# A change to a kernel

A Trainium2 kernel in raw Bass. Each change is traced through the code before it is run; then its result is given, and at the end why.

## The inputs

From the reference program:

~~~python
D_MODEL = 2048
BATCH = 1
SEQ = 256
DEPTH = 2
DEC_BATCH = 8
DEC_SEQ = 1
PAST_LEN = 2048
PAGE_SIZE = 128
N_A_LAYERS = DEPTH // 2
N_B_LAYERS = DEPTH - N_A_LAYERS
RMS_EPS = 1e-6
D_POOL = D_MODEL
POOL_WINDOWS = (2, 4, 8, 16)
N_POOL_GROUPS = len(POOL_WINDOWS)
POOL_GROUP_DIM = D_POOL // N_POOL_GROUPS
POOL_STATE = max(POOL_WINDOWS) - 1
HEAD_DIM = 128
DIL_PATTERNS = ((128, 1), (512, 4), (2048, 16))
N_DIL_GROUPS = len(DIL_PATTERNS)
HEADS_PER_GROUP = D_MODEL // 256
N_KV_HEADS = HEADS_PER_GROUP // 2
KV_DIM = N_KV_HEADS * HEAD_DIM
DIL_BLOCK = 128
MAX_WINDOW = max(w for w, _ in DIL_PATTERNS)
N_MEM = 256
MEM_HEADS = 4
MEM_HEAD_DIM = 128
MEM_DIM = MEM_HEADS * MEM_HEAD_DIM
D_FF = -(-8 * D_MODEL // (3 * 256)) * 256
kernel_name = 'yoco_pool_dilated_mem_decoder_step'
~~~

The reference program's inputs, by name, type and shape:

~~~text
x_prompt: float32 [1, 256, 2048]
x_sample: float32 [8, 1, 2048]
mem_prompt: float32 [1, 256, 2048]
state_pool: float32 [1, 8, 15, 2048]
cache_win_k: float32 [8, 2048, 4, 128]
cache_win_v: float32 [8, 2048, 4, 128]
cache_mem_k: float32 [2, 8, 256, 4, 128]
cache_mem_v: float32 [2, 8, 256, 4, 128]
norm_mix: float32 [2, 2048]
norm_mem_q: float32 [2, 2048]
norm_mem_kv: float32 [2, 2048]
norm_ffn: float32 [2, 2048]
pool_w_in: float32 [1, 2048, 2048]
pool_w_group: float32 [1, 4, 512, 512]
pool_scale: float32 [1, 2048]
pool_w_out: float32 [1, 2048, 2048]
norm_kv: float32 [2048]
w_k_shared: float32 [2048, 512]
w_v_shared: float32 [2048, 512]
dil_w_q: float32 [1, 2048, 3072]
dil_w_o: float32 [1, 1024, 2048]
mem_w_q: float32 [2, 2048, 512]
mem_w_k: float32 [2, 2048, 512]
mem_w_v: float32 [2, 2048, 512]
mem_w_o: float32 [2, 512, 2048]
ffn_w_gate: float32 [2, 2048, 5632]
ffn_w_up: float32 [2, 2048, 5632]
ffn_w_down: float32 [2, 5632, 2048]
norm_final: float32 [2048]
~~~

## The kernel

This version passes the check below. Parts that the changes do not touch are left out, as marked.

~~~python
from contextlib import ExitStack
import numpy as np
import concourse.bass as bass
from concourse import mybir
F32 = mybir.dt.float32
F32R = mybir.dt.float32r
ALU = mybir.AluOpType
ACT = mybir.ActivationFunctionType
AX = mybir.AxisListType
P = 128
D = 2048
DC = D // P
TP = 256
TS = 8
T = TP + TS
# ... lines 16 to 19 left out
KVH = 4
NG = 3
# ... lines 22 to 32 left out
GAIN = {"memkv": (0, 16), "mix": (32, 48), "memq": (64, 80), "ffn": (96, 112), "kv": (128,), "final": (144,),
        "scale": (160,)}
PHASES = [
# ... lines 36 to 43 left out
    ("dq", 24, 12), ("dk", 0, 16), ("do", 8, 8),
# ... lines 45 to 48 left out
N0, G0 = {}, {}
# ... lines 50 to 55 left out
TURN0, _t = {}, 0
for _name, _nb, _ni in PHASES:
    if _nb == 0:
        TURN0[_name] = _t
        _t += _ni
CACHED = [(("mem", 0), 7), (("mem", 1), 8), (("x", 0), 11), (("x", 1), 12), (("x", 2), 13), (("state", 0), 14)]
for _l in range(2):
    CACHED += [((f"mk{_l}", i), s) for i, s in enumerate((9, 10, 5, 9))]
    CACHED += [((f"mv{_l}", i), s) for i, s in enumerate((0, 1, 2, 9))]
    if _l == 0:
        CACHED += [(("dk", b), 15 + b) for b in range(TS)]
# ... lines 67 to 83 left out
SQ0 = {"memq0": 0, "ffn0": 1, "kv": 2, "memq1": 3, "ffn1": 4, "final": 5}
STAT = {"mem": 1, "mix0": 2, "memq0": 3, "ffn0": 4, "kv": 5, "memq1": 6, "ffn1": 7, "final": 8}
def trunk(nc, a, o):
    (y_p, y_s, pool_p, pool_s, wk_p, wv_p, k_s, v_s, mem_k_p, mem_v_p) = o
    ctx = ExitStack()
    with ctx:
        def sb(name, shape, dt=F32):
            return ctx.enter_context(nc.sbuf_tensor(name, shape, dt))
        def sem(name):
            return ctx.enter_context(nc.semaphore(name))
# ... lines 94 to 112 left out
        kv_flat = sb("kv_flat", [P, KVH * T + 2 * MEMD])
        KT = kv_flat[:, 0:KVH * T].rearrange("p (h t) -> p h t", h=KVH)
        V = kv_flat[:, KVH * T:KVH * T + 2 * MEMD].rearrange("p (c k) -> p c k", c=2)
        mask = sb("mask", [P, NG, 2 * P])
        ident = sb("ident", [P, P])
        ones = sb("ones", [P, P])
# ... lines 119 to 121 left out
        ssq = sb("ssq", [P, 2, T])
# ... lines 123 to 126 left out
        tmp = sb("tmp", [P, 2360])
        qd = att[:, 0:12 * T].rearrange("p (a g h t) -> p a g h t", a=2, g=NG, h=2)
        qm = att[:, 0:4 * T].rearrange("p (h t) -> p h t", h=NH_MEM)
        def KTb(b):
            home, at = ((att, 0), (kx, 0), (kx, 1548), (att, 1548))[b] if b < 4 else (xs_flat, (b - 4) * 1548)
            return home[:, at:at + 1548].rearrange("p (k j) -> p k j", k=12)
        def shared_rows(kind, b):
            late = (N0["do"] + 2) % NSPLIT, (N0["do"] + 3) % NSPLIT
            if kind == "dk":
# ... lines 136 to 140 left out
            return xs_flat[:, 4 * 1548:4 * 1548 + 1536] if b == 3 else KTb(b - 4).rearrange("p k j -> p (k j)")[:, 0:1536]
# ... lines 142 to 144 left out
        QzD = att[:, 3168:3936].rearrange("p (g b k h) -> p g b k h", g=NG, b=TS, k=KVH)
        QzM = att[:, 3936:4064].rearrange("p (b h c) -> p b h c", b=TS, h=NH_MEM)
        gateF = tmp[:, 0:2 * T].rearrange("p (m t) -> p m t", m=2)
        siluF = tmp[:, 2 * T:4 * T].rearrange("p (m t) -> p m t", m=2)
        upF = tmp[:, 4 * T:6 * T].rearrange("p (m t) -> p m t", m=2)
        UP = TP + 16
        U, Ta, Tb = (tmp[:, i * 2 * UP:(i + 1) * 2 * UP].rearrange("p (m t) -> p m t", m=2) for i in range(3))
        wsum = tmp[:, 6 * UP:6 * UP + 128].rearrange("p (m b) -> p m b", m=DC)
        ut = tmp[:, 6 * UP + 128:6 * UP + 128 + DC * 23].rearrange("p (m t) -> p m t", m=DC)
        usm = tmp[:, 2200:2216].rearrange("p (m b) -> p m b", m=2)
        us2 = tmp[:, 2216:2232].rearrange("p (m b) -> p m b", m=2)
        invc = tmp[:, 2232:2296].rearrange("p (g t) -> p g t", g=4)
        stage = att[:, 0:1024]
        stage2 = att[:, 1024:2048]
        stage_m = tmp[:, 0:1024]
        stage_u = kv_flat[:, 0:1024]
        zF = xs_flat[:, 0:16 * T].rearrange("p (j m t) -> p j m t", j=8, m=2)
        gain_rows = att[:, 2048:2304]
        VT = att[:, 2048:2048 + 4 * T].rearrange("p (h t) -> p h t", h=KVH)
        S = tmp[:, 0:1152]
        def scores_of(h):
            return (kx[:, 3096:3864], xs_flat[:, 7744:8128]) if h == NH - 1 else (S[:, 0:768], S[:, 768:1152])
        Pn = tmp[:, 1152:1536]
        PT = tmp[:, 1536:1920]
        Pm = tmp[:, 0:1024].rearrange("p (a q j) -> p a q j", a=2, q=2)
        PTm = tmp[:, 1024:1536].rearrange("p (k t) -> p k t", k=2)
        PsD = tmp[:, 0:774].rearrange("p (b g j) -> p b g j", b=2, g=NG)
        PsDf = tmp[:, 0:774].rearrange("p (b j) -> p b j", b=2)
        PTzD = tmp[:, 776:1544].rearrange("p (g b k h) -> p g b k h", g=NG, b=TS, k=KVH)
        PTzM = tmp[:, 1808:2064].rearrange("p (k b h c) -> p k b h c", k=2, b=TS, h=NH_MEM)
        Os = tmp[:, 1552:1808].rearrange("p (b d) -> p b d", b=2)
        Vrep = tmp[:, 2064:2320].rearrange("p (b d) -> p b d", b=2)
        std = sb("std", [P, T])
        stdc = sb("stdc", [P, 3])
        sq = sb("sq", [P, 2, T])
        Vsm = sq[0:TS, :, :].rearrange("p m t -> p (m t)")[:, 0:MEMD]
        sq_flat = sq[:, :, :].rearrange("p m t -> p (m t)")
        PsM = sq[:, :, 0:TP]
        acc = ctx.enter_context(nc.psum_tensor("acc", [P, 4, 512], F32))
        ab = ctx.enter_context(nc.psum_tensor("ab", [P, 4, 512], F32))
        ident_in, gains_in, mask_in = sem("ident_in"), sem("gains_in"), sem("mask_in")
        raw_in = [[sem(f"raw_in{i}_{half}") for half in range(2)] for i in range(NSPLIT)]
        hi_ready, lo_ready = sem("hi_ready"), sem("lo_ready")
        half_used = sem("half_used")
        turned = sem("turned")
        acc_free = sem("acc_free")
        high_ready, low_ready = sem("high_ready"), sem("low_ready")
        xs_ready = sem("xs_ready")
        xs_high = sem("xs_high")
        h_ready = sem("h_ready")
        stat_ready, std_ready = sem("stat_ready"), sem("std_ready")
        sq_ready, sq_added = sem("sq_ready"), sem("sq_added")
        xhi_ready, rows_summed, diag_ready = sem("xhi_ready"), sem("rows_summed"), sem("diag_ready")
        silu_ready = sem("silu_ready")
        zeros_ready = sem("zeros_ready")
        s_ready, s_free = sem("s_ready"), sem("s_free")
        nb_ready, e_ready, p_ready = sem("nb_ready"), sem("e_ready"), sem("p_ready")
# ... lines 202 to 207 stand in the diff
        cached_in = [sem(f"cached_in{i}") for i in range(31)]
        y_ready = sem("y_ready")
        y_out = [sem("y_out0"), sem("y_out1")]
        rms_ready = sem("rms_ready")
        y_stored = sem("y_stored")
        stored = [sem("stored0"), sem("stored1")]
        out_done = sem("out_done")
        side_turned, side_free = sem("side_turned"), sem("side_free")
        vs_done = sem("vs_done")
        vrep_in = sem("vrep_in")
# ... lines 218 to 229 left out
        def weight_source(n):
# ... lines 231 to 250 left out
            if name == "dq":
                hp, g = divmod(i // 2, NG)
# ... lines 253 to 265 left out
        def cached(key, j=0):
# ... lines 267 to 269 left out
            if key == ("x", 0):
                return tmp[:, 0:BLK]
# ... lines 272 to 280 left out
            if key == ("dk", 0):
                return (mKT[:, 0, 0:2, :], mKT[:, 0, 2:4, :])[j].rearrange("p h t -> p (h t)") if j < 2 else mV[:, 0, 0, :]
            return shared_rows(*key)[:, j * MEMD:(j + 1) * MEMD]
        def load_cached(eng, key):
# ... lines 285 to 302 left out
            else:
                src = a["cache_win_k" if kind == "dk" else "cache_win_v"][i].rearrange("t h d -> t (h d)")
# ... lines 305 to 309 left out
        def landed(eng, n, half, more=0):
# ... lines 311 to 326 left out
        def _(eng):
# ... lines 328 to 349 left out
            def cols(w, k0, nk, c):
# ... lines 351 to 360 left out
            while n < NBLOCKS:
                name = [p for p, nb, _ in PHASES if nb and N0[p] <= n][-1]
                if name in in_loop and n == N0[name]:
# ... lines 364 to 366 left out
                    if name[2] == "g":
                        loop_blocks(name, turns, per, lambda i, j: cols(
                            a["ffn_w_gate" if j < 2 else "ffn_w_up"][l], 8 * (j % 2), 8, i * 256 + f0 * P))
                    else:
                        loop_blocks(name, turns, per, lambda i, j: cols(
# ... lines 372 to 379 left out
            for c in range(3):
                dst, src = (y_p[0, c * P:(c + 1) * P, :], raw[:, c, :]) if c < 2 else (y_s[:, 0, :], att[0:TS, 0:D])
                for k in range(2):
                    eng.wait_ge(y_out[k], c + 1)
                    cols = slice(k * 1024, (k + 1) * 1024)
                    eng.dma_start(dst[:, cols], src[:, cols]).then_inc(y_stored, 16)
            eng.wait_ge(y_stored, 16 * 6)
        @block.scalar
        def _(eng):
# ... lines 389 to 398 left out
            def root(k, width=T, cols=0):
                eng.wait_ge(stat_ready, k)
                if width:
                    last = nc.scalar.activation(std[:, 0:width], ab[:, 3, 0:width], ACT.Sqrt, bias=eps[:, :], scale=1.0 / D)
                if cols:
                    last = nc.scalar.activation(stdc[:, 0:2], ab[:, 3, 300:302], ACT.Sqrt, bias=eps[:, :], scale=1.0 / D)
                if cols == 3:
# ... lines 406 to 414 left out
            def side_copy(k, out):
                eng.wait_ge(side_turned, k + 1)
                rows, width = out.shape
                nc.scalar.copy(out, ab[0:rows, 0:2, :].rearrange("p b c -> p (b c)")[:, 0:width]).then_inc(side_free, 1)
            def copy_item(g, out, in_):
                eng.wait_ge(acc_free, g)
                nc.scalar.copy(out, in_).then_inc(acc_free, 1)
            def gain_column(gen, m):
                return GAIN["kv"][0] + m if gen == "kv" else GAIN[gen[:-1]][int(gen[-1])] + m
            def squares(gen, j, g):
                q = SQ0[gen]
                eng.wait_ge(acc_free, g + 1)
                if j > 1 or j and q:
                    eng.wait_ge(sq_added, 7 * q + j - 1)
                nc.scalar.activation((sq if j else ssq)[:, :, :], x[:, 2 * j:2 * j + 2, :], ACT.Square).then_inc(sq_ready, 1)
            def high_tiles(gen, m0, g=None):
                if g is not None:
                    eng.wait_ge(acc_free, g + 1)
                for m in (m0, m0 + 1):
                    c = gain_column(gen, m)
                    nc.scalar.activation(xs[:, m, 0, :], x[:, m, :], ACT.Copy, scale=gains[:, c:c + 1]).then_inc(xs_high, 1)
                if g is not None:
                    squares(gen, m0 // 2, g)
            def high_items(gen, l):
                upto(N0[f"mo{l}"] + 3)
                for i in range(4):
                    for j in range(2):
                        high_tiles(gen, 4 * i + 2 * j, G0[f"mo{l}"] + 2 * i + j)
# ... lines 443 to 448 left out
            def memory_queries(l):
# ... lines 450 to 453 left out
                root(STAT[f"memq{l}"])
# ... lines 455 to 478 left out
            def ffn(l):
                for part in range(3):
                    n, g, turns = N0[f"f{l}g{part}"], G0[f"f{l}g{part}"], PARTS[part] // 2
                    def turn(i):
                        hi(n + 2, 4 * i)
                        if part == 0 and isinstance(i, int):
                            root(STAT[f"ffn{l}"])
                            nc.scalar.preload_act_table(ACT.Silu)
                        hi(n + 3, 4 * i)
                        eng.wait_ge(acc_free, 2 * i + (g + 1))
# ... lines 489 to 510 left out
            def high_x(gen, m, src, width):
                c = GAIN[gen[:-1]][0 if gen == "memkv0" else int(gen[-1])] + m
                return nc.scalar.activation(xs[:, m, 0, 0:width], src, ACT.Copy, scale=gains[:, c:c + 1]).then_inc(xhi_ready, 1)
# ... lines 514 to 525 left out
            eng.wait_ge(acc_free, G0["xload"] + 1)
# ... lines 527 to 532 left out
            root(STAT["mem"], TP)
# ... lines 534 to 540 left out
            eng.wait_ge(std_ready, STAT["mem"] + 1)
# ... lines 542 to 551 left out
            root(STAT["mix0"])
            upto(N0["grp"] + 1)
            for gi in range(4):
                upto(N0["grp"] + gi + 2)
                for j in range(2):
                    g = G0["grp"] + 2 * gi + j
                    eng.wait_ge(half_used, 2 * (N0["grp"] + gi) + 1 + j)
                    eng.wait_ge(acc_free, g)
# ... lines 560 to 562 left out
                    last.then_inc(acc_free, 1)
# ... lines 564 to 575 left out
            root(STAT["kv"])
# ... lines 577 to 586 left out
            def dil_exp(h):
                c = 2 * (h == NH - 1)
                softmax_exp([(part, part, c + i, 4 + c + i) for i, part in enumerate(scores_of(h))])
            for hp in range(4):
                for j in range(6):
                    upto(N0["dq"] + 6 * hp + j + 2)
                    if hp == 0 and j == 1:
                        side_copy(SIDE["vt"], V.rearrange("p c k -> p (c k)"))
                        side_copy(SIDE["vt"] + 1, Vsm)
                    if hp and j in (0, 2):
                        dil_exp(2 * hp - 2 + j // 2)
            gk = G0["dk"]
# ... lines 599 to 610 stand in the diff
                softmax_exp([(PsDf[:, q, :], ab[:, q, 0:387], 16 + q, 20 + q)])
            dil_keys(0)
            dil_exp(6)
            dil_keys(1)
            dil_exp(7)
            for b in range(2, 6):
                dil_keys(b)
            dil_samples_exp(0)
            for b in range(6, TS):
# ... lines 620 to 628 left out
            for j in range(8):
                upto(N0["f1d2"] + 3 * (j // 2) + 4)
                squares("final", j, G0["f1d2"] + j)
            upto(NBLOCKS - 1)
            nc.scalar.preload_act_table(ACT.Sqrt)
            root(STAT["final"], 0, 3)
            for k in range(1, 6, 2):
                eng.wait_ge(turned, TURN0["y"] + k + 1)
# ... lines 637 to 641 left out
        def _(eng):
            mm = nc.tensor.matmul
# ... lines 644 to 647 left out
            def item_free(g, more=0):
                if g >= 2:
                    eng.wait_ge(acc_free, more + (g - 1))
            def products(out, s, col, tile, first, last):
                hi_, lo_ = tile
                w_hi, w_lo = whi[:, s, col:col + P], wlo[:, s, col:col + P]
                mm(out, w_hi, hi_, start=first, stop=False)
                mm(out, w_hi, lo_, start=False, stop=False)
                return mm(out, w_lo, hi_, start=False, stop=last)
            def xtile(k, width=T):
                return xs[:, k, 0, 0:width], xs[:, k, 1, 0:width]
            def htile(k, width=T):
                h, k = (hA, k) if k < 8 else (hB, k - 8)
                return h[:, k, 0, 0:width], h[:, k, 1, 0:width]
            def xs_wait(gen):
                return lambda k: eng.wait_ge(xs_ready, 16 * GEN[gen] + k + 1)
            def h_wait(base):
                return lambda k: eng.wait_ge(h_ready, base + k // 2 + 1) if k % 2 == 0 else None
            def pair_item(n, g, nb, tile, ready=None, nmore=0, gmore=0, width=T, after_first=None, halves=None):
                item_free(g, gmore)
                for i in range(nb):
                    for k in range(8):
# ... lines 670 to 673 left out
                        for m in range(2):
                            last = products(acc[:, 2 * (g % 2) + m, 0:width], (n + i) % NSPLIT, k * 256 + m * P,
                                            tile(8 * i + k, width), i == k == 0, i == nb - 1 and k == 7)
# ... lines 677 to 682 left out
            def pair_phase(name, items, nb, tile, ready=None, width=T, after_first=None):
                for j in range(items):
                    pair_item(N0[name] + nb * j, G0[name] + j, nb, tile, ready if j == 0 else None, width=width,
# ... lines 686 to 704 left out
            def value_phase(name, samples, tile=None, ready=None, after=None):
# ... lines 706 to 709 left out
                for i in range(4):
                    s = (n + i) % NSPLIT
                    for k in range(4):
# ... lines 713 to 716 left out
                        for c in range(3 if samples else 2):
                            out, t0, tn = (acc[:, 2 * (g % 2) + c, :], c * P, P) if c < 2 else (acc[0:TS, 2 * ((g + 1) % 2), :], TP, TS)
                            x_hi, x_lo = (part[:, t0:t0 + tn] for part in (tile or xtile)(4 * i + k))
                            w_hi, w_lo = whi[:, s, k * 512:(k + 1) * 512], wlo[:, s, k * 512:(k + 1) * 512]
                            mm(out, x_hi, w_hi, start=i == k == 0, stop=False)
                            mm(out, x_hi, w_lo, start=False, stop=False)
                            last = mm(out, x_lo, w_hi, start=False, stop=i == 3 and k == 3)
# ... lines 724 to 734 left out
            def turn_item(g, parts):
                item_free(g)
                for rows, j, n, src in parts:
                    last = nc.tensor.transpose(acc[0:rows, 2 * (g % 2) + j // 4, (j % 4) * P:(j % 4) * P + n],
                                               src, ident[0:src.shape[0], 0:src.shape[0]])
                last.then_inc(turned, 1)
            def row_statistics(k, d, samples):
                eng.wait_ge(diag_ready, d)
                for c in range(2):
                    last = mm(ab[:, 3, c * P:(c + 1) * P], ones[:, :], sq_flat[:, c * P:(c + 1) * P], start=True, stop=True)
# ... lines 745 to 760 stand in the diff
                sc, vo = 2 * (g % 2), 2 * ((g + 1) % 2)
                def scores(h):
                    eng.wait_ge(acc_free, g + h // 2 + 1)
                    if h == 0:
                        eng.wait_ge(kt_free, k0 + 4)
                    if h >= 2:
                        eng.wait_ge(e_ready, E0[f"m{l}"] + h - 1)
                    for q in range(2):
                        last = mm(ab[:, h % 2, q * TP:(q + 1) * TP], qm[:, h, q * P:(q + 1) * P], mKT[:, l, h, :],
# ... lines 770 to 778 left out
                def weigh(h):
# ... lines 780 to 783 left out
                    for k in range(2):
                        last = mm(ab[:, 3, o:o + TP], mV[:, l, k, h * P:(h + 1) * P], PTm[:, k, :], start=k == 0, stop=k == 1)
                    last.then_inc(o_ready, 1)
                def turn_keys(b):
                    key = (f"mk{l}", b // 2)
                    cached_landed(eng, key)
                    if b == 4:
                        eng.wait_ge(acc_free, g + 1)
# ... lines 792 to 800 left out
                def sample_scores(q):
                    eng.wait_ge(qz_ready, l + 1)
                    eng.wait_ge(kt_free, k0 + TS)
                    for h in range(NH_MEM):
                        for b in range(4 * q, 4 * q + 4):
                            r = 32 * (b % 4)
                            last = mm(acc[r:r + NH_MEM, sc + q, 0:TP], QzM[:, b, h, :], KTm(b)[:, h, :],
# ... lines 808 to 815 left out
                def sample_values(q, between=None):
# ... lines 817 to 819 left out
                    for k in range(2):
                        for h in range(NH_MEM):
                            for b in range(4 * q, 4 * q + 4):
                                rows = cached((f"mv{l}", b // 2)).rearrange("p (b k c) -> p b k c", b=2, k=2)
                                r = 32 * (b % 4)
                                last = mm(acc[r:r + NH_MEM, vo + q, 0:P], PTzM[:, k, b, h, :],
# ... lines 826 to 833 left out
                pair_item(n, g, 2, xtile, xs_wait(f"memq{l}"), after_first=lambda: statistics(STAT[f"memq{l}"]),
# ... lines 835 to 856 left out
            def dil_scores(h):
                a_, hh, kv = (h // 2) % 2, h % 2, h // 2
                eng.wait_ge(acc_free, G0["dq"] + 3 * (h // 2) + 3)
# ... lines 860 to 863 left out
                for g in range(NG):
                    mm(ab[:, g // 2, (g % 2) * TP:(g % 2 + 1) * TP], qd[:, a_, g, hh, P:TP], KT[:, kv, 0:TP],
                       start=True, stop=True)
                for g in range(NG):
                    last = mm(ab[:, 2, g * P:(g + 1) * P], qd[:, a_, g, hh, 0:P], KT[:, kv, 0:P], start=True, stop=True)
# ... lines 869 to 876 left out
            def dil_out(h):
                following(eng, pt_ready)
                v = slice((h // 2) * P, (h // 2 + 1) * P)
                mm(ab[:, 3, 0:TP], V[:, 0, v], PT[:, 0:TP], start=True, stop=False)
                mm(ab[:, 3, P:TP], V[:, 1, v], PT[:, TP:TP + P], start=False, stop=True).then_inc(o_ready, 1)
            gk = G0["dk"]
            def dil_turn_keys(b):
                cached_landed(eng, ("dk", b))
                for part in range(2):
                    turn_item(gk + 2 * b + part, [(P, i, P, cached(("dk", b), j // 4)[:, (j % 4) * P:(j % 4 + 1) * P])
# ... lines 887 to 892 stand in the diff
                    for kv in range(KVH):
                        for b in range(4 * q, 4 * q + 4):
                            r = 32 * (b % 4)
                            last = mm(ab[r:r + NH, q, g * 129:(g + 1) * 129], QzD[:, g, b, kv, :], KTb(b)[:, KVH * g + kv, :],
                                      start=g == kv == 0, stop=kv == KVH - 1, skip_group_check=True)
                            if g == NG - 1 and kv == KVH - 1:
                                last.then_inc(scored, 1)
            def dil_turn_samples(q):
                following(eng, p_ready)
                for g in range(NG):
                    last = nc.tensor.transpose(ab[:, 2, g * P:(g + 1) * P], PsD[:, q, g, 0:P], ident[:, :])
                last.then_inc(t_ready, 1)
            def dil_sample_values(q, between=None):
# ... lines 906 to 908 left out
                for g in range(NG):
                    for kv in range(KVH):
                        for b in range(4 * q, 4 * q + 4):
# ... lines 912 to 914 left out
                            last = mm(ab[r:r + NH, (3, 0)[q], 0:P], PTzD[:, g, b, kv, :],
                                      cached(("dv", b), g)[:, kv * P:(kv + 1) * P], start=g == kv == 0,
                                      stop=g == NG - 1 and kv == KVH - 1)
                            if g == NG - 1 and kv == KVH - 1:
# ... lines 919 to 924 left out
            def dil_last():
# ... lines 926 to 931 left out
                dil_turn_keys(3)
                dil_out(6)
                dil_turn_keys(4)
                dil_turn(7)
                dil_sample_scores(0)
                dil_out(7)
                dil_turn_keys(5)
                dil_turn_keys(6)
                dil_turn_samples(0)
# ... lines 941 to 948 stand in the diff
            eng.wait_ge(zeros_ready, 1)
            for c in range(2):
                cached_landed(eng, ("mem", c))
                for j in range(2):
                    turn_item(G0["memload"] + 2 * c + j, [(P, m, P, cached(("mem", c))[:, (8 * j + m) * P:(8 * j + m + 1) * P])
                                                          for m in range(8)])
            eng.wait_ge(gains_in, GAINS_IN)
            turn_item(G0["xload"], [(P, 0, P, gain_rows[:, 0:P]), (P, 1, 48, gain_rows[0:48, P:2 * P])])
            def memory_keys_out(l):
                eng.wait_ge(acc_free, G0[f"memk{l}"] + 2)
                turn_item(G0[f"memkt{l}"], [(P, 4 * c + h, P, mKT[:, l, h, c * P:(c + 1) * P])
                                            for c in range(2) for h in range(NH_MEM)])
            value_phase("memv0", False, None, xs_wait("memkv0"), lambda: row_statistics(STAT["mem"], 1, False))
            for c in range(3):
# ... lines 963 to 967 left out
                else:
# ... lines 969 to 972 left out
                    last.then_inc(turned, 1)
# ... lines 974 to 977 left out
            pair_phase("memk0", 2, 2, xtile, width=TP)
            value_phase("memv1", False, htile, lambda k: eng.wait_ge(low_ready, k + 1))
            memory_keys_out(0)
            pair_phase("memk1", 2, 2, htile, width=TP)
            memory_keys_out(1)
            pair_phase("win", 8, 2, xtile, xs_wait("mix0"), after_first=lambda: row_statistics(STAT["mix0"], 2, True))
# ... lines 984 to 991 left out
            def ffn(l):
                for part in range(3):
                    g_, d_ = f"f{l}g{part}", f"f{l}d{part}"
                    turns = PARTS[part] // 2
                    if part == 0:
                        pair_item(N0[g_], G0[g_], 2, xtile, xs_wait(f"ffn{l}"), after_first=lambda: statistics(STAT[f"ffn{l}"]))
# ... lines 998 to 1016 left out
            pair_phase("ksh", 2, 2, xtile, xs_wait("kv"), after_first=lambda: statistics(STAT["kv"]))
            def turn_shared(k, of, g):
                eng.wait_ge(acc_free, g + 2)
                side_turn(SIDE[k], [(P, 4 * c + h, P, of[:, h, c * P:(c + 1) * P]) for c in range(2) for h in range(KVH)])
            def turn_shared_samples(k, of):
                side_turn(SIDE[k] + 1, [(TS, h, P, of[:, h, TP:T]) for h in range(KVH)])
            keys = {0: lambda: turn_shared("kt", KT, G0["ksh"]), 1: lambda: turn_shared_samples("kt", KT)}
# ... lines 1024 to 1026 left out
            steps = [lambda h: dil_scores(h), lambda h: dil_scores(h + 1), lambda h: dil_turn(h), lambda h: dil_out(h),
                     lambda h: dil_turn(h + 1), lambda h: dil_out(h + 1)]
            for hp in range(4):
                for g in range(NG):
                    n, gi = N0["dq"] + 6 * hp + 2 * g, G0["dq"] + 3 * hp + g
                    first = (lambda hp=hp, g=g: steps[2 * g](2 * hp - 2)) if hp else None
                    pair_item(n, gi, 2, xtile, xs_wait("mix1") if hp == g == 0 else None, after_first=first,
                              halves=values if hp == g == 0 else None)
                    if hp:
                        steps[2 * g + 1](2 * hp - 2)
            dil_last()
            eng.wait_ge(h_ready, hd + NH + 1)
            pair_phase("do", 8, 1, htile)
            mem_layer(1)
# ... lines 1041 to 1049 stand in the diff
                    eng.wait_ge(std_ready, STAT["final"] + 1)
                elif k > 3:
                    eng.wait_ge(y_out[k % 2], 1)
                rows, t0 = (P, c * P) if c < 2 else (TS, TP)
                for m in range(8):
                    last = nc.tensor.transpose((ab if c == 1 else acc)[0:rows, 2 * (g % 2) + m // 4, (m % 4) * P:(m % 4 + 1) * P],
                                               xg[:, 8 * j + m, t0:t0 + rows], ident[:, :])
                last.then_inc(turned, 1)
        @block.vector
        def _(eng):
# ... lines 1060 to 1073 left out
            def banks(g, width=T):
                return acc[:, 2 * (g % 2):2 * (g % 2) + 2, 0:width]
            def columns(g):
                return acc[:, 2 * (g % 2):2 * (g % 2) + 2, :].rearrange("p b (s c) -> p (b s) c", c=P)
            def twice(ap):
                return ap.rearrange("p (o t) -> p o t", o=1).to_broadcast([P, 2, ap.shape[1]])
            def rms(k, width=T, cols=0, signal=None):
                eng.wait_ge(std_ready, k + 1)
                if width:
                    v.reciprocal(R[:, 0:width], std[:, 0:width])
                if cols:
                    v.reciprocal(Rc[:, 0:2], stdc[:, 0:2])
                if cols == 3:
# ... lines 1087 to 1090 left out
            def split_x(gain, m0, width=T):
                def dst(m, part):
                    return xs[:, m, part, 0:width]
                for m in (m0, m0 + 1):
                    v.tensor_scalar(dst(m, 0), x[:, m, 0:width], gains[:, gain + m:gain + m + 1], None, ALU.mult)
                eng.drain()
                for m in (m0, m0 + 1):
                    v.scalar_tensor_tensor(out=dst(m, 1), in0=x[:, m, 0:width], scalar=gains[:, gain + m:gain + m + 1],
                                           in1=dst(m, 0).bitcast(F32), op0=ALU.mult, op1=ALU.subtract).then_inc(xs_ready, 1)
            def low_tiles(gen, m0):
                for m in (m0, m0 + 1):
                    c = GAIN["kv"][0] + m if gen == "kv" else GAIN[gen[:-1]][int(gen[-1])] + m
                    eng.wait_ge(xs_high, XS0[gen] + m + 1)
                    v.scalar_tensor_tensor(out=xs[:, m, 1, :], in0=x[:, m, :], scalar=gains[:, c:c + 1],
                                           in1=xs[:, m, 0, :].bitcast(F32), op0=ALU.mult, op1=ALU.subtract).then_inc(xs_ready, 1)
            def add_x(g, m0):
                dst = x[:, m0:m0 + 2, :]
                v.tensor_tensor(dst, banks(g), dst, ALU.add).then_inc(acc_free, 1)
            def final_tiles(m0):
                eng.drain()
                for m in (m0, m0 + 1):
                    c = GAIN["final"][0] + m
                    last = v.tensor_scalar(xg[:, m, :], x[:, m, :], gains[:, c:c + 1], None, ALU.mult)
                last.then_inc(y_ready, 1)
            def split_h(h, t, src, tn=2):
# ... lines 1116 to 1118 left out
            def stage_item(g, k, rows, width=2 * 512):
                dst = (stage_u, stage2, stage_m, stage_u)[k]
                flat = acc[0:rows, 2 * (g % 2):2 * (g % 2) + 2, :].rearrange("p b c -> p (b c)")
                v.tensor_copy(dst[0:rows, 0:width], flat[:, 0:width]).then_inc(acc_free, 1)
            v.memset(ones[:, :], 1.0)
            v.memset(eps[:, :], EPS)
            v.memset(ab[:, :, :], 0.0).then_inc(zeros_ready, 1)
            for c in range(2):
                for j in range(2):
                    eng.wait_ge(turned, TURN0["memload"] + 2 * c + j + 1)
                    v.tensor_copy(memT[:, 8 * j:8 * j + 8, c * P:(c + 1) * P], columns(G0["memload"] + 2 * c + j)).then_inc(acc_free, 1)
            eng.wait_ge(turned, TURN0["xload"] + 1)
            v.tensor_copy(gains[:, :], acc[:, 2 * (G0["xload"] % 2), 0:176]).then_inc(acc_free, 1)
            eng.drain()
            def low_x(gen, m, src, width):
                c = GAIN[gen[:-1]][0 if gen == "memkv0" else int(gen[-1])] + m
                eng.wait_ge(xhi_ready, 16 * XHI[gen] + m + 1)
                v.scalar_tensor_tensor(out=xs[:, m, 1, 0:width], in0=src, scalar=gains[:, c:c + 1],
                                       in1=xs[:, m, 0, 0:width].bitcast(F32), op0=ALU.mult, op1=ALU.subtract).then_inc(xs_ready, 1)
# ... lines 1138 to 1147 left out
            def memory_keys(l, j):
                block_used(N0[f"memk{l}"] + 2 * j + 1)
                g = G0[f"memk{l}"] + j
                v.tensor_tensor(mKT[:, l, 2 * j:2 * j + 2, :], banks(g, TP), twice(R[:, 0:TP]), ALU.mult).then_inc(acc_free, 1)
            def memory_values(l):
# ... lines 1153 to 1156 left out
                last.then_inc(acc_free, 1)
            def memory_keys_staged(l):
                eng.wait_ge(turned, TURN0[f"memkt{l}"] + 1)
# ... lines 1160 to 1169 left out
            rms(STAT["mem"], TP, 2)
# ... lines 1171 to 1174 left out
            for c in range(3):
                for j in range(2 if c < 2 else 1):
                    g = G0["xt"] + 2 * c + j
                    eng.wait_ge(turned, TURN0["xt"] + 2 * c + j + 1)
                    if c < 2:
                        v.tensor_copy(x[:, 8 * j:8 * j + 8, c * P:(c + 1) * P], columns(g)).then_inc(acc_free, 1)
                    else:
                        v.tensor_copy(x[:, :, TP:T].rearrange("p (h m) b -> p m b h", h=2),
                                      acc[:, 2 * (g % 2), 0:P].rearrange("p (m b h) -> p m b h", b=TS, h=2)).then_inc(acc_free, 1)
                        eng.drain()
            upto(N0["memk0"] + 1)
            for j in range(2):
                g = G0["st"] + j
                eng.wait_ge(turned, TURN0["st"] + j + 1)
                for q in range(2):
                    w = 2 << (2 * j + q)
                    rows = columns(g)[:, 4 * q:4 * q + 4, 0:TS * NST].rearrange("p s (b t) -> p s b t", t=NST)
                    last = v.tensor_reduce(wsum[:, 8 * j + 4 * q:8 * j + 4 * q + 4, :], rows[:, :, :, NST - (w - 1):NST],
                                           AX.X, ALU.add)
                last.then_inc(acc_free, 1)
            upto(N0["memk0"] + 2)
            eng.wait_ge(stat_ready, STAT["mem"])
# ... lines 1197 to 1200 left out
            v.tensor_reduce(ssq[:, 0, 0:TS], squares.rearrange("p m b -> p b m"), AX.X, ALU.add).then_inc(diag_ready, 1)
# ... lines 1202 to 1222 left out
            v.memset(tmp[:, 0:6 * UP], 0.0)
            eng.drain()
            for j in range(8):
                n, g = N0["win"] + 2 * j, G0["win"] + j
                upto(n + 2)
                if j == 0:
                    eng.wait_ge(mask_in, 32)
                    rms(STAT["mix0"])
# ... lines 1231 to 1238 left out
                v.tensor_tensor(usm, b[:, :, TP:T], twice(R[:, TP:T]), ALU.mult).then_inc(acc_free, 1)
# ... lines 1240 to 1243 left out
                for i in range(gi + 1):
                    dst, first = (Ta, Tb)[i % 2], 2 * step - 1
                    v.tensor_tensor(dst[:, :, first:UP], src[:, :, first:UP], src[:, :, first - step:UP - step], ALU.add)
# ... lines 1247 to 1259 left out
            for gi in range(4):
                upto(N0["grp"] + gi + 2)
                for j in range(2):
                    block_used(N0["grp"] + gi)
                    eng.wait_ge(acc_free, G0["grp"] + 2 * gi + j + 1)
# ... lines 1265 to 1303 left out
            def mem_attention(l):
# ... lines 1305 to 1307 left out
                def queries(j):
                    block_used(n + 2 * j + 1)
                    v.tensor_tensor(qm[:, 2 * j:2 * j + 2, :], banks(g + j), twice(R[:, :]), ALU.mult).then_inc(acc_free, 1)
# ... lines 1311 to 1331 left out
                def samples_turned(q):
                    following(eng, t_ready)
                    cols = ab[:, q, 0:2 * P].rearrange("p (k m r) -> p k m r", k=2, r=32)
                    dst = PTzM.rearrange("p k b h c -> p k b (h c)")
                    for k in range(2):
                        last = v.tensor_copy(dst[:, k, 4 * q:4 * q + 4, 0:16:NH_MEM + 1], cols[:, k, :, 0:NH_MEM])
# ... lines 1338 to 1344 left out
                rms(STAT[f"memq{l}"])
# ... lines 1346 to 1396 left out
            def ffn(l, gen):
                for part in range(3):
                    n, g, turns = N0[f"f{l}g{part}"], G0[f"f{l}g{part}"], PARTS[part] // 2
                    e0 = 22 * l + sum(PARTS[:part]) // 2
                    def turn(i, h, t):
                        first = part == 0 and isinstance(i, int)
                        lo(n + 2, 4 * i)
                        if first:
                            rms(STAT[f"ffn{l}"])
                        lo(n + 3, 4 * i)
                        block_used(n + 1, 4 * i)
                        v.tensor_tensor(gateF, banks(g), twice(R[:, :]), ALU.mult).then_inc(acc_free, 1)
# ... lines 1409 to 1414 left out
                        v.tensor_tensor(upF, banks(g + 1), siluF, ALU.mult).then_inc(acc_free, 1)
# ... lines 1416 to 1419 left out
                    first = 0
                    if part == 0:
                        turn(0, hA, slice(0, 2))
                        first = 1
                    with eng.Fori(first, 4) as i:
# ... lines 1425 to 1427 left out
                    if part < 2:
                        nd, gd = N0[f"f{l}d{part}"], G0[f"f{l}d{part}"]
                        with eng.Fori(0, 4) as i:
                            for j in range(2):
# ... lines 1432 to 1435 left out
                                v.tensor_tensor(dst, banks(gd + j), dst, ALU.add).then_inc(acc_free, 1)
                        eng.drain()
                        at[0] = nd + 18
                    else:
                        at[0] = n + 4 * turns + 2
                        nd = N0[f"f{l}d2"]
                        for q in range(4):
                            upto(nd + 3 * q + 4)
                            for j in range(2):
                                block_used(nd + 3 * q + 2, half=1 + j)
                                add_x(G0[f"f{l}d2"] + 2 * q + j, 4 * q + 2 * j)
                                if gen is None:
                                    final_tiles(4 * q + 2 * j)
                                elif j:
                                    low_tiles(gen, 4 * q)
                            if gen is not None:
                                low_tiles(gen, 4 * q + 2)
# ... lines 1453 to 1455 left out
            for j in range(2):
                upto(n + 2 * j + 2)
                if j == 0:
                    rms(STAT["kv"])
                upto(n + 2 * j + 3)
                block_used(n + 2 * j + 1)
                v.tensor_tensor(KT[:, 2 * j:2 * j + 2, :], banks(G0["ksh"] + j), twice(R[:, :]), ALU.mult).then_inc(acc_free, 1)
            v.memset(Vrep, 0.0)
            for j in range(2):
# ... lines 1465 to 1468 left out
                        low_tiles("mix1", m)
                        if m == 2:
                            upto(N0["dq"] + 1)
                block_used(N0["vsh"] + 2 * j + 1)
                v.tensor_tensor(VT[:, 2 * j:2 * j + 2, :], banks(G0["vsh"] + j), twice(R[:, :]), ALU.mult).then_inc(acc_free, 1)
            upto(N0["dq"] + 1)
            for m in range(DC // 2, DC, 2):
                low_tiles("mix1", m)
            eng.wait_ge(stored[0], STORED[4])
# ... lines 1478 to 1484 stand in the diff
                S0 = lower.rearrange("p (g j) -> p g j", g=NG)
# ... lines 1486 to 1491 stand in the diff
                upper, lower = scores_of(h)
                d = 2 * (h == NH - 1)
                inverses(d)
                for (src, w, o_) in ((upper, TP, 0), (lower, P, TP)):
                    v.tensor_tensor(Pn[:, o_:o_ + w], src[:, 0:w], src[:, w:2 * w], ALU.add)
                eng.drain()
                for (src, w, o_) in ((upper, TP, 0), (lower, P, TP)):
                    v.tensor_tensor(Pn[:, o_:o_ + w], Pn[:, o_:o_ + w], src[:, 2 * w:3 * w], ALU.add)
                eng.drain()
                for i, (w, o_) in enumerate(((TP, 0), (P, TP))):
                    last = v.tensor_scalar(Pn[:, o_:o_ + w], Pn[:, o_:o_ + w], small[:, 12 + d + i:13 + d + i], None, ALU.mult)
                last.then_inc(p_ready, 1)
            def dil_turned():
                following(eng, t_ready)
                v.tensor_copy(PT[:, :], ab[:, 3, 0:384]).then_inc(pt_ready, 1)
# ... lines 1507 to 1514 stand in the diff
                    upto(n + 2)
                    if j % 2:
                        block_used(n)
                        dst = qd[:, hp % 2, j // 2]
                        v.tensor_tensor(dst, banks(g), twice(R[:, :]), ALU.mult).then_inc(acc_free, 1)
                        eng.drain()
# ... lines 1521 to 1526 stand in the diff
            def dil_samples_probabilities(q):
                inverses(16 + q, 1)
                v.tensor_scalar(PsDf[:, q, :], PsDf[:, q, :], small[:, 28 + q:29 + q], None, ALU.mult).then_inc(p_ready, 1)
                eng.drain()
                v.tensor_reduce(small[:, 8 + q:9 + q], PsD[:, q, :, P], AX.X, ALU.add)
            def dil_samples_turned(q):
                following(eng, t_ready)
                cols = ab[:, 2, 0:3 * P].rearrange("p (g m r) -> p g m r", g=NG, r=32)
                dst = PTzD.rearrange("p g b k h -> p g b (k h)")
                for c in range(2):
                    last = v.tensor_copy(dst[:, :, 4 * q:4 * q + 4, c::NH + 2], cols[:, :, :, c:NH:2])
                last.then_inc(pt_ready, 1)
            def dil_samples_rows(q):
# ... lines 1540 to 1565 stand in the diff
            eng.drain()
            for j in range(8):
                n = N0["do"] + j
                upto(n + 2)
                block_used(n)
                add_x(G0["do"] + j, 2 * j)
                if j < 7:
                    upto(n + 3)
                low_tiles("memq1", 2 * j)
            mem_layer(1)
            ffn(1, None)
            rms(STAT["final"], 0, 3, rms_ready)
            for k in range(0, 6, 2):
                eng.wait_ge(turned, TURN0["y"] + k + 1)
                rows, dst, src, r = output_item(k)
                v.tensor_scalar(dst, src, r, None, ALU.mult).then_inc(y_out[0], 1)
        @block.gpsimd
        def _(eng):
# ... lines 1584 to 1590 stand in the diff
            def taken(g):
                eng.wait_ge(acc_free, g + 1)
            def load_memory_rows(l):
                eng.wait_ge(half_used, 2 * N0[f"mq{l}"])
                load_cached(eng, (f"mk{l}", 2))
                eng.wait_ge(kt_ready, KT0[f"m{l}"] + 2)
                load_cached(eng, (f"mk{l}", 3))
                eng.wait_ge(half_used, 2 * (N0[f"mq{l}"] + 4))
                for i in range(3):
# ... lines 1600 to 1618 left out
            for j in range(2):
                eng.wait_ge(side_free, SIDE["ut"] + j + 1)
                src, cols = (stage_m, stage_u)[j], slice(1024 * j, 1024 * (j + 1))
                eng.dma_start(pool_p[0, 0, :, cols], src[0:NST, :]).then_inc(stored[j], 16)
                eng.dma_start(pool_s[0, :, NST - 1, cols], src[NST:NST + TS, :]).then_inc(stored[j], 16)
# ... lines 1624 to 1638 left out
            load_cached(eng, ("dk", 0))
            eng.wait_ge(scored, SC0["m0"] + TS)
            for b in (1, 2):
                load_cached(eng, ("dk", b))
            eng.wait_ge(vs_done, 16)
            for b in range(TS):
                r = 32 * (b % 4)
                dst = Vrep[r:r + NH, b // 4, :]
                src = v_s[b, 0].rearrange("k (o d) -> k o d", o=1).to_broadcast([KVH, 2, P])
                eng.dma_start(dst, src).then_inc(vrep_in, 16)
            eng.wait_ge(half_used, 2 * (N0["do"] - 1))
            for key in (("dk", 3), ("dv", 0)):
                load_cached(eng, key)
            eng.wait_ge(half_used, 2 * N0["do"])
            for key in [("dk", b) for b in range(4, TS)] + [("dv", b) for b in range(1, 4)]:
# ... lines 1654 to 1661 left out
            add_squares("final")
# ... lines 1663 to 1670 left out
_OUTS = [(1, TP, D), (TS, 1, D), (1, 1, NST, D), (1, TS, NST, D), (1, TP, KVH, P), (1, TP, KVH, P), (TS, 1, KVH, P),
         (TS, 1, KVH, P), (2, 1, TP, NH_MEM, P), (2, 1, TP, NH_MEM, P)]
# ... lines 1673 to 1694 left out
~~~

## The check

Each version is built for the chip and then run in the instruction-level simulator with its race detector on. The run must end, and the outputs must be finite and agree with the reference within bounds. A version can fail by a data race, a semaphore race, a deadlock, NaN or inf, wrong values, a read of memory that it has not written, or a refusal by the build. The simulator fills memory that was never written with NaN and refuses most reads of bytes that still belong to an earlier tile.

## Change 1, to the kernel above

~~~diff
--- before.py
+++ after.py
@@ -202,6 +202,7 @@
         t_ready, pt_ready = sem("t_ready"), sem("pt_ready")
         o_ready, os_ready = sem("o_ready"), sem("os_ready")
         scored = sem("scored")
+        own_keys = sem("own_keys")
         kt_ready, kt_free = sem("kt_ready"), sem("kt_free")
         qz_ready = sem("qz_ready")
         v_used = sem("v_used")
@@ -599,12 +600,13 @@
             def dil_keys(b):
                 if b in (0, 3):
                     eng.wait_ge(s_ready, NH_MEM + (NH - 2 if b == 0 else NH))
-                for part in range(2):
+                for part in range(1 if b == TS - 1 else 2):
                     g = gk + 2 * b + part
                     eng.wait_ge(turned, TURN0["dk"] + 2 * b + part + 1)
-                    if part:
+                    if part == (b < TS - 1):
+                        eng.wait_ge(turned, TURN0["dk"] + 2 * b + 2)
                         nc.scalar.copy(KTb(b)[:, :, P].rearrange("p (g k) -> p g k", g=NG),
-                                       KT[:, :, TP + b].rearrange("p (o k) -> p o k", o=1).to_broadcast([P, NG, KVH]))
+                                       KT[:, :, TP + b].rearrange("p (o k) -> p o k", o=1).to_broadcast([P, NG, KVH])).then_inc(own_keys, 1)
                     copy_item(g, KTb(b)[:, 6 * part:6 * part + 6, 0:P],
                               acc[:, 2 * (g % 2):2 * (g % 2) + 2, :].rearrange("p b (s c) -> p (b s) c", c=P)[:, 0:6, :])
             def dil_samples_exp(q):
@@ -745,16 +747,18 @@
                 if samples:
                     last = mm(ab[:, 3, TP:T], ones[:, :], ssq[:, 0, 0:TS], start=True, stop=True)
                 last.then_inc(stat_ready, 1)
-            def statistics(k, width=T, cols=0):
+            def statistics(k):
                 eng.wait_ge(sq_added, 7 * (k - 2))
-                for m in range(2 if width else 0):
-                    last = mm(ab[:, 3, 0:width], ones[:, :], ssq[:, m, 0:width], start=m == 0, stop=m == 1)
-                for c in range(cols):
+                for m in range(2):
+                    last = mm(ab[:, 3, 0:T], ones[:, :], ssq[:, m, :], start=m == 0, stop=m == 1)
+                last.then_inc(stat_ready, 1)
+            def final_statistics(of, first):
+                for c in range(3):
                     tn = P if c < 2 else TS
                     for m in range(2):
-                        last = mm(ab[0:tn, 3, 300 + c:301 + c], ssq[:, m, c * P:c * P + tn], ones[:, 0:1],
-                                  start=m == 0, stop=m == 1)
-                last.then_inc(stat_ready, 1)
+                        last = mm(ab[0:tn, 3, 300 + c:301 + c], of[:, m, c * P:c * P + tn], ones[:, 0:1],
+                                  start=first and m == 0, stop=not first and m == 1, skip_group_check=True)
+                return last
             def mem_attention(l):
                 n, g = N0[f"mq{l}"], G0[f"mq{l}"]
                 h0, k0 = H0[f"m{l}"], KT0[f"m{l}"]
@@ -887,6 +891,7 @@
                                                   for i, j in enumerate(range(6 * part, 6 * part + 6))])
             def dil_sample_scores(q):
                 eng.wait_ge(acc_free, gk + 8 * q + 8)
+                eng.wait_ge(own_keys, 4 * q + 4)
                 if q == 0:
                     eng.wait_ge(s_free, NH)
                 for g in range(NG):
@@ -941,8 +946,8 @@
                 dil_turn_keys(7)
                 dil_sample_scores(1)
                 dil_sample_values(0)
+                dil_turn_samples(1)
                 dil_turn_outputs(0)
-                dil_turn_samples(1)
                 dil_sample_values(1)
                 dil_turn_outputs(1)
             eng.wait_ge(ident_in, 16)
@@ -1041,9 +1046,12 @@
             for k in range(6):
                 c, j = divmod(k, 2)
                 g = G0["y"] + k
+                if k == 1:
+                    eng.wait_ge(sq_added, 7 * SQ0["final"] + 6)
+                    final_statistics(ssq, True)
+                    eng.wait_ge(sq_ready, 8 * SQ0["final"] + 8)
+                    final_statistics(sq, False).then_inc(stat_ready, 1)
                 eng.wait_ge(y_ready, 4 * j + 4)
-                if k == 3:
-                    statistics(STAT["final"], 0, 3)
                 if k < 2:
                     item_free(g)
                 elif k == 3:
@@ -1478,7 +1486,7 @@
             eng.wait_ge(stored[1], STORED[5])
             v.memset(QzD, 0.0)
             eng.drain()
-            def dil_max(h):
+            def dil_masked(h):
                 following(eng, s_ready)
                 upper, lower = scores_of(h)
                 S1 = upper.rearrange("p (g j) -> p g j", g=NG)
@@ -1486,6 +1494,8 @@
                 v.tensor_tensor(S1, ab[:, 0:2, :].rearrange("p b (g j) -> p (b g) j", j=TP)[:, 0:NG, :], mask[:, :, :], ALU.add)
                 v.tensor_tensor(S0, ab[:, 2, 0:384].rearrange("p (g j) -> p g j", g=NG), mask[:, :, P:2 * P], ALU.add).then_inc(s_free, 1)
                 eng.drain()
+            def dil_max(h):
+                upper, lower = scores_of(h)
                 c = 2 * (h == NH - 1)
                 maxima([(upper, c, AX.X), (lower, c + 1, AX.X)])
             def dil_probabilities(h):
@@ -1507,8 +1517,8 @@
             def dil_finish(h):
                 following(eng, o_ready)
                 head_out(h, 0)
-            steps = [lambda h: (dil_max(h), dil_probabilities(h)), lambda h: None,
-                     lambda h: (dil_turned(), dil_max(h + 1), dil_probabilities(h + 1)), lambda h: dil_finish(h), lambda h: dil_turned(), lambda h: dil_finish(h + 1)]
+            steps = [lambda h: (dil_masked(h), dil_max(h), dil_probabilities(h)), lambda h: None,
+                     lambda h: (dil_turned(), dil_masked(h + 1), dil_max(h + 1), dil_probabilities(h + 1)), lambda h: dil_finish(h), lambda h: dil_turned(), lambda h: dil_finish(h + 1)]
             for hp in range(4):
                 for j in range(6):
                     n, g = N0["dq"] + 6 * hp + j, G0["dq"] + 3 * hp + j // 2
@@ -1521,6 +1531,11 @@
                         v.tensor_copy(QzD[:, j // 2, :, hp, 2 * hp:2 * hp + 2], dst[:, :, TP:T].rearrange("p h b -> p b h"))
                     if hp:
                         steps[j](2 * hp - 2)
+            def dil_last_key_copied():
+                g = G0["dk"] + 2 * TS - 1
+                eng.wait_ge(turned, TURN0["dk"] + 2 * TS)
+                eng.wait_ge(acc_free, g)
+                v.tensor_copy(KTb(TS - 1)[:, 6:12, 0:P], columns(g)[:, 0:6, :]).then_inc(acc_free, 1)
             def dil_samples_max(q):
                 eng.wait_ge(scored, SC0["dil"] + 4 * q + 4)
                 maxima([(ab[:, q, 0:387], 16 + q, AX.X)])
@@ -1540,26 +1555,29 @@
                 eng.wait_ge(v_used, VU0["dil"] + 4 * q + 4)
                 v.scalar_tensor_tensor(out=Os[:, q, :], in0=Vrep[:, q, :], scalar=small[:, 8 + q:9 + q],
                                        in1=ab[:, (3, 0)[q], 0:P], op0=ALU.mult, op1=ALU.add).then_inc(os_ready, 1)
+            dil_masked(6)
             dil_max(6)
+            dil_masked(7)
+            dil_probabilities(6)
             dil_max(7)
-            dil_probabilities(6)
             dil_turned()
+            dil_finish(6)
             dil_probabilities(7)
-            dil_finish(6)
             dil_turned()
-            dil_finish(7)
             v.memset(PTzD, 0.0)
             eng.drain()
             dil_samples_max(0)
+            dil_finish(7)
             dil_samples_probabilities(0)
             dil_samples_turned(0)
+            dil_last_key_copied()
             dil_samples_max(1)
             dil_samples_probabilities(1)
             eng.wait_ge(vrep_in, 16 * TS)
             dil_samples_rows(0)
+            dil_samples_turned(1)
             following(eng, t_ready)
             samples_out(acc[:, 0, 0:P], NH, 0)
-            dil_samples_turned(1)
             dil_samples_rows(1)
             following(eng, t_ready)
             samples_out(acc[:, 1, 0:P], NH, 1).then_inc(h_ready, 1)
@@ -1584,7 +1602,7 @@
             gp = nc.gpsimd
             def add_squares(gen):
                 q = SQ0[gen]
-                for j in range(1, 8):
+                for j in range(1, 7 if gen == "final" else 8):
                     eng.wait_ge(sq_ready, 8 * q + j + 1)
                     gp.tensor_tensor(ssq[:, :, :], ssq[:, :, :], sq[:, :, :], ALU.add).then_inc(sq_added, 1)
                     eng.drain()
~~~

### Trace

1. Hunks in order.
 - Semaphore `own_keys` is added.
 - ScalarE `dil_keys(b)`: one part for b = 7, two otherwise. The own-key copy into `KTb(b)[:, :, P]` moves to part 1 (b < 7) or part 0 (b = 7), with a wait on `turned` and an increment of `own_keys`.
 - TensorE `statistics` loses its column form. `final_statistics(of, first)` writes `ab` bank 3, columns 300..302, in two halves.
 - `dil_sample_scores(q)` waits `own_keys` >= 4q+4.
 - `dil_last` on TensorE: `dil_turn_samples(1)` moves ahead of `dil_turn_outputs(0)`.
 - Final turn loop: statistics move to k == 1, taking `ssq` after 6 adds and `sq` directly.
 - VectorE: `dil_max` splits into `dil_masked` and `dil_max`; `dil_last_key_copied` is added; the tail is reordered.
 - GpSimd `add_squares("final")` runs j = 1..6.

2. `part == (b < TS - 1)`: for b = 0 it is `part == True`, so part 1. For b = 7 it is `part == False`, so part 0. One own-key copy per b, hence `own_keys` reaches 8. `dil_sample_scores(0)` needs 4 (b = 0..3), `dil_sample_scores(1)` needs 8. All increments come from ScalarE in order, so a value of 4 means b = 0..3 finished.

3. Does the added wait `turned >= TURN0["dk"] + 2*b + 2` block? For b < 7 part 1 it equals the wait just made. For b = 7 part 0 it waits for the second transpose item, g = gk+15, before copying item gk+14. Issuing item gk+15 needs `item_free`: `acc_free >= g-1 = gk+14`, meaning items to gk+13 are freed. Those are b = 6's copies, done earlier by ScalarE. No cycle. The wait also ensures the raw rows of b = 7 have been read before KTb(7) column P is written, as the old part-1 placement did.

4. `dil_last_key_copied`: g = gk+15, waits `turned` 16 and `acc_free >= gk+15`, meaning items to gk+14 are freed. It writes `KTb(7)[:, 6:12, 0:P]` from `columns(g)[:, 0:6, :]`: shape [128, 6, 128] on both sides. The old copy for part 1 was the same: `6*part` = 6, bank 2*(g%2). g parity is that of gk+15; both forms use it. The increment gives gk+16, the value `dil_sample_scores(1)` wants (gk+8+8). ScalarE's copy column P and this copy's 0:P are disjoint bytes.
 KTb(7) = xs_flat at 3*1548 = 4644..6192. Does it overlap cached source rows? Source rows of dk 7 are read by transposes before `turned` 16. Closed by that wait.
 Could VectorE stall? `acc_free` gk+15 requires ScalarE's part 0 of b = 7. ScalarE order is: dil_keys(0), exp 6, keys 1, exp 7, keys 2..5, `dil_samples_exp(0)`, keys 6, 7, then `dil_samples_exp(1)` presumably. `dil_samples_exp(0)` needs `nb` from `dil_samples_max(0)`, earlier on VectorE. No cycle.

5. TensorE order in the tail: ... turn_keys(3), out(6), turn_keys(4), `dil_turn(7)`, sample_scores(0), out(7), turn_keys(5), (6), turn_samples(0), turn_keys(7), sample_scores(1), sample_values(0), turn_samples(1), turn_outputs(0), sample_values(1), turn_outputs(1).
 Semaphore sharing: `t_ready` counts: turn(6), turn(7), turn_samples(0), then turn_samples(1), turn_outputs(0), turn_outputs(1). VectorE takes: turned, turned, samples_turned(0), samples_turned(1), samples_out(0), samples_out(1). The orders match.
 `p_ready` on TensorE: turn(6), turn(7), samples 0, samples 1; VectorE increments in that order. `o_ready` likewise: finish(6), then finish(7).

6. Heads 6 and 7. `dil_masked(6)`, `dil_max(6)`, `dil_masked(7)`, `dil_probabilities(6)`, `dil_max(7)`. `scores_of(6)` is S in `tmp`, `scores_of(7)` is `kx[:, 3096:3864]` and `xs_flat[:, 7744:8128]`, disjoint. Does `dil_masked(7)` wait for something needing `dil_probabilities(6)`? TensorE's scores of 7 need `s_free` from `dil_masked(6)`; nothing printed ties them to p_ready, and the old order also had `dil_max(7)` before `dil_probabilities(6)`. The `small` columns differ: c = 0 and 2.
 ScalarE: exp 6 waits `nb_ready`, keys(0) first waits `s_ready >= NH_MEM + NH - 2`; exp 7 after keys(1). keys(1) writes kx from 0 to 1548 and needs `turned`.
 keys(2) writes kx 1548..3096, just below 3096. Keys 3 write `att` 1548..3096.
 Keys 4..7 occupy xs_flat 0..6192, below 7744. No clash with head 7's scores.

7. Pn: probabilities(7) writes `Pn` after `dil_turned()` for head 6, whose `t_ready` proves the transposes read Pn. `dil_finish(6)` before `dil_probabilities(7)`: it waits o_ready from `dil_out(6)`, which follows turn_keys(3) and needs `pt_ready` from `dil_turned()`. turn_keys(3) needs `acc_free` to gk+5 or so, from ScalarE keys up to 2, which sit after exp(7). exp(7) needs `dil_max(7)`, already issued. Then keys(2) waits `turned` for its items; fine. Does any of that need probabilities(7)? `dil_turn(7)` comes after out(6). No cycle.
 `PT` for head 7 is written by the second `dil_turned()`; `dil_out(6)` has finished because `dil_turn(7)` followed it and `t_ready` fires in completion order. `dil_turn` writes `ab` bank 3 while `head_out(6)` read bank 3; dil_finish(6) previously came after probabilities(7), and TensorE's guard in `dil_turn` is left out. It presumably follows p_ready(7); under the new order p_ready(7) comes after finish(6), which orders it more strongly.

8. `dil_finish(7)` now follows `dil_samples_max(0)`. `dil_samples_max(0)` waits `scored` from `dil_sample_scores(0)`, issued before `dil_out(7)`. `v.memset(PTzD)` covers tmp 776..1544, which overlaps Pn (1152..1536) and not PT (1536..1920) except 1536..1544.
 Question: is PT still being read by `dil_out(7)` when the memset writes 1536..1544? The old order had `dil_finish(7)`, which waits o_ready of out(7), before the memset. Now the memset follows the second `dil_turned()` directly, and that call itself fires `pt_ready` to start `dil_out(7)`.
 PTzD ends at 1544: 768 = 3*8*4*8 elements, 776+768 = 1544. PT = `tmp[:, 1536:1920]`. The overlap is 8 fp32 columns.

9. Following it through: `dil_out(7)` reads `PT[:, 0:TP]` = tmp 1536..1792 as its moving operand, after `following(eng, pt_ready)`. VectorE issues `v.tensor_copy(PT, ...)` then `v.memset(PTzD, 0.0)` with no wait between. TensorE and VectorE are independent streams that synchronise only through semaphores. TensorE meanwhile does sample_scores(0), which comes before `dil_out(7)` and needs `acc_free` gk+8, `own_keys` 4 and `s_free`; none of these waits on the memset. The memset is therefore unordered against the read, in either direction. The memset would also usually land before the read, zeroing probabilities for the first 8 key columns of PT.
 Could a later wait close it? The first o_ready wait is in `dil_finish(7)`, after `dil_samples_max(0)`, hence after the memset. It does not.

10. Other overlap: PsD in tmp 0..774 holds sample exponentials written by ScalarE after `nb_ready`; head 7's scores live outside tmp, and head 6's S (0..1152) was consumed by probabilities(6). The memset over S's tail 776..1152 follows that on the same engine after drains.

11. Final statistics. `sq_added >= 7*5+6 = 41` and six final adds give 35+6 = 41. Then `sq_ready >= 48` covers the eighth square, in `sq`; its write waits `sq_added` 7*5+6 = 41 for j = 7. `first and m == 0` starts column c = 0, and each c restarts. The start for c = 1 clears the bank's written bits for the quadrants, including column 300's. The second half, with start False, then overwrites columns 300 and 301 rather than adding, since bits are tracked per quadrant and column and `first_mm` clears the whole 2 KiB bank; within c, m = 1 still adds. Column 302 (8 partitions, quadrant 0) clears quadrant 0 only. So c = 0 loses its `ssq` part in all quadrants, and c = 1 in quadrant 0: the final norms become wrong. A second, certain numeric fault, met later at the end of the run.

12. Weighing: the PTzD memset against `dil_out(7)`'s PT read is an unordered access pair present on every schedule, and it comes earlier than the final statistics. The race detector is on and it is expected to be reported first; the final statistics alone would give wrong values. Forecast: data race.

Verdict before the run: it fails with a data race (chance of passing: 3 in 100).

### Result

The version failed with a data race.

~~~text
RaceCondition: Single-core race (core 0)
WRITE(tmp) without proper synchronization with prior op WRITE(tmp) which is DVE instruction #1099, but this WRITE is only synchronized with DVE instructions through #1098.
Prior Instruction I-15711 : DVE TensorCopy wait:S[t_ready]>=16 out=[dt.float32@tmp_set+1536:[[2360, 128], [1, 384]]] in=[dt.float32@ab_set+1536:[[2048, 128], [1, 384]]]  update:S[pt_ready]++1
Current Instruction I-15712 : DVE Memset out=[dt.float32@tmp_set+776:[[2360, 128], [1, 768]]] mode=Const constant=0 
~~~

## Trying a fix

Steps 8 and 9 name the slip. The message gives its write-write side: memset I-15712 (tmp 776..1544) meets TensorCopy I-15711 (PT from 1536, DVE #1099), with sync only through #1098. The memset must follow `dil_finish(7)`. Step 11's repeated `start` also needs mending.

~~~diff
--- before.py
+++ after.py
@@ -758,5 +758,5 @@
                     for m in range(2):
                         last = mm(ab[0:tn, 3, 300 + c:301 + c], of[:, m, c * P:c * P + tn], ones[:, 0:1],
-                                  start=first and m == 0, stop=not first and m == 1, skip_group_check=True)
+                                  start=first and c == m == 0, stop=not first and m == 1, skip_group_check=True)
                 return last
             def mem_attention(l):
@@ -1565,8 +1565,8 @@
             dil_probabilities(7)
             dil_turned()
+            dil_samples_max(0)
+            dil_finish(7)
             v.memset(PTzD, 0.0)
             eng.drain()
-            dil_samples_max(0)
-            dil_finish(7)
             dil_samples_probabilities(0)
             dil_samples_turned(0)
~~~

The `o_ready` wait in `dil_finish(7)` covers both the copy, through `pt_ready`, and the read of `PT`; the drain still precedes `dil_samples_turned(0)`. `PsD` ends at 774, so its exponentials miss the memset. One `start` over 128 partitions clears the bits once: columns 300 to 302 first overwrite, then add. No semaphore count changes. The risk is another hazard in the reordered tail or in left-out lines. Chance of passing: 85 in 100.

The patched version passed the check.

The run confirms that the two hunks together remove the failure; neither was tested alone, so the `start` hunk rests on step 11's arithmetic, and the patched version was not run on a chip. The patch leaves the two views overlapping and orders the memset after the last use of the shared columns. It gives up only the memset's place before `dil_samples_max(0)`; the moved `dil_finish(7)` stays. A start for `PT` at column 1544 would also separate these two views; a start above 1680 would run `PT` into `Vrep`, which begins at 2064.

## Why change 1 failed

The deciding rule, that a DVE write over bytes of an unsynchronized earlier DVE write is a race, comes from the message. Before the change `dil_finish(7)` stood ahead of the memset and protected both the copy and the read.

For the final statistics, the PSUM page gives the rule: a `start` clears the written bits of the whole bank in its quadrants, so a later product without it overwrites.

A chip would be harmed: the Trainium skill ("The Big Picture") says engines run in parallel, ordered only by semaphores. Zeros could replace head 7's weights for queries 0 to 7 (not run).

The trace in hindsight. Steps 8 and 9 decided it: the 8 shared columns and "with no wait between". Step 9 followed the memset against `dil_out(7)`'s read; the message names the copy's write instead, from the same overlap and the same moved wait.

One statement needs correcting. Step 9, "the first 8 key columns of PT": `PT` holds keys on partitions, so its columns 0 to 7 are queries 0 to 7.

Step 7's guard in `dil_turn` rested on left-out lines.

Step 11's second fault holds by the PSUM page of the Trainium skill: the `start` of c = 1 clears the bits of column 300 in all quadrants, and that of c = 2 clears those of columns 300 and 301 in quadrant 0. The patched version lacks it, through `start=first and c == m == 0`. The failing run did not report it.

To carry over. When a wait such as `dil_finish(7)` is moved past a memset, compare the column ranges of all views carved from the same buffer, and check what that wait ordered for any overlap, even of 8 columns.
